# A change to a kernel

A Trainium2 kernel in raw Bass. Each change is traced through the code before it is run; then its result is given, and at the end why.

## The inputs

From the reference program:

~~~python
D_MODEL = 2048
BATCH = 1
SEQ = 256
DEPTH = 2
N_A_LAYERS = DEPTH // 2
N_B_LAYERS = DEPTH - N_A_LAYERS
HEAD_DIM = 128
ROT_DIM = HEAD_DIM // 4
ROPE_THETA = 500000.0
NORM_EPS = 1e-6
NEG_INF = -1e30
A_PATTERNS = ((128, 1), (512, 4), (2048, 16))
N_A_GROUPS = len(A_PATTERNS)
A_HEADS = 8
A_GROUP_WIDTH = A_HEADS * HEAD_DIM
A_QKV_WIDTH = N_A_GROUPS * 3 * A_GROUP_WIDTH
BAND_BLOCK = 128
B_HEADS = 8
B_QK_WIDTH = B_HEADS * 2 * HEAD_DIM
B_V_DIM = 2 * HEAD_DIM
B_V_WIDTH = B_HEADS * B_V_DIM
Q_BLOCK = 128
D_FF = 4 * D_MODEL
N_MOD = 6
kernel_name = "yoco_dilated_diffattn_adaln_trunk"
~~~

The reference program's inputs, by name, type and shape:

~~~text
x: float32 [1, 256, 2048]
c: float32 [1, 2048]
positions: int32 [1, 256]
ada_w: float32 [2, 2048, 12288]
ada_b: float32 [2, 12288]
norm_g: float32 [2, 2, 2048]
a_w_qkv: float32 [1, 2048, 9216]
a_q_gain: float32 [1, 3, 128]
a_k_gain: float32 [1, 3, 128]
a_w_o: float32 [1, 1024, 2048]
kv_ada_w: float32 [2048, 4096]
kv_ada_b: float32 [4096]
kv_norm_g: float32 [2048]
kv_w_k: float32 [2048, 2048]
kv_w_v: float32 [2048, 2048]
kv_k_gain: float32 [2, 128]
b_w_q: float32 [1, 2048, 2048]
b_q_gain: float32 [1, 2, 128]
b_lambda: float32 [1, 4, 128]
b_subln_g: float32 [1, 256]
b_w_o: float32 [1, 2048, 2048]
mlp_w1: float32 [2, 2048, 8192]
mlp_w2: float32 [2, 8192, 2048]
~~~

## The kernel

This version passes the check below. Parts that the changes do not touch are left out, as marked.

~~~python
import math
from contextlib import ExitStack
import numpy as np
import concourse.bass as bass
from concourse import mybir
P = 128
SEQ = 256
T = SEQ // P
D = 2048
KT = D // P
NC = 512
PK = 2
PIECES = KT // PK
QK = 4
SLOTS = 6
ADA_SLOTS = 2
HD = 128
HEADS_A = 8
GROUPS = 3
# ... lines 20 to 23 left out
NEG = -1e30
SCALE = float(HD) ** -0.5
LAM_INIT = 0.8 - 0.6 * math.exp(-0.3)
LAYERS = 2
MAPS = 4
# ... lines 29 to 47 left out
    def up(self, k=1):
        self.n += k
        return self.n
# ... lines 51 to 58 left out
def cols(i, size):
    return slice(i * size, (i + 1) * size)
def after(*lists, first=0):
    return [(c, j) for c, js in enumerate(lists, first) for j in js]
# ... lines 63 to 83 left out
def trunk(nc, gate_rows, x_in, vecs_in, pos_in, gain_rot_in, gain_cols_in, subg_in, lamb_in, ada_in, bias_cols_in, w_in, out):
    ctx = ExitStack()
    with ctx:
        def sb(name, shape, dt=F32):
            return ctx.enter_context(nc.sbuf_tensor(name, shape, dt))
# ... lines 89 to 108 left out
        masks = sb("masks", [P, 4, 3 * P], BF16)
# ... lines 110 to 120 left out
        cos8 = sb("cos8", [P, T * MAPS, ROT])
        sin8 = sb("sin8", [P, T * MAPS, 2, HALF])
# ... lines 123 to 132 left out
        m8 = sb("m8", [P, 8])
# ... lines 134 to 160 left out
        qT = sb("qT", [P, 16, T * P])
        kT = sb("kT", [P, MAPS, T * P])
        vv = sb("vv", [P, T, NC])
        sm = sb("sm", [P, MAPS, 3 * P])
        rot = sb("rot", [P, 2, T * MAPS, ROT])
        residue_i = sm[:, 0, 0:2 * P].bitcast(I32)
        dist = sm[:, 1, 0:P].bitcast(I32)
        residue = sm[:, 2, 0:P].bitcast(BF16)
        cols_in = sm[:, 3, 0:P]
        ada_start = [ada_raw[:, 0, :], ada_raw[:, 1, :],
                     *(qT[:, a * 8:(a + 1) * 8, :].rearrange("p a b -> p (a b)") for a in range(2))]
        main = [[ctx.enter_context(nc.psum_tensor(f"main{p}{t}", [P, NC], F32)) for t in range(T)] for p in range(2)]
        tr = [ctx.enter_context(nc.psum_tensor(f"tr{b}", [P, NC], F32)) for b in range(2)]
        sc = ctx.enter_context(nc.psum_tensor("sc", [P, NC], F32))
        ov = ctx.enter_context(nc.psum_tensor("ov", [P, NC], F32))
# ... lines 176 to 206 left out
        sc_full, sc_free = sem("sc_full"), sem("sc_free")
        ov_full, ov_free = sem("ov_full"), sem("ov_free")
# ... lines 209 to 224 left out
        def _(sp):
# ... lines 226 to 245 left out
            def chunk(ch, pieces=PIECES, ada=(), then={}):
                for j in range(pieces):
                    weight_piece()
                    if (ch, j) in ada:
                        ada_piece()
                    if j in then:
                        then[j]()
# ... lines 253 to 280 left out
            for g in range(GROUPS):
# ... lines 282 to 315 left out
        def _(pe):
# ... lines 317 to 323 left out
            def gemm(par, pairs, hi, lo, side=None, ready=None):
                claim_main(par)
                for j in range(pairs):
# ... lines 327 to 331 left out
                    for k in range(PK):
                        kt = PK * j + k
                        wc = slice(k * NC, (k + 1) * NC)
                        for t in range(T):
                            acc_ps, tc = main[par][t], slice(t * P, (t + 1) * P)
# ... lines 337 to 423 left out
            def build(pairs=PIECES, source=None, modulate=True, ahead=4, between=0):
# ... lines 425 to 442 left out
                        pe.wait_ge(tr_free[j % 2], first[j % 2] + j // 2 + 2 + late)
                for _ in range(ahead):
                    transposes()
                return {j: [transposes] for j in range(pairs - ahead)}, ready
            def qk_transposes():
                pe.wait_ge(roped, n["roped"].up())
                for t in range(T):
                    claim_tr(t)
# ... lines 451 to 465 stand in the diff
                    pe.wait_ge(ready, n[name].up())
                    claim_tr(i)
                    for c in range(3):
                        last = pe.transpose(tr[i][:, c * P:(c + 1) * P], sm[:, m, c * P:(c + 1) * P], ident[:, :])
                    last.then_inc(pt_full, 1)
                return step
            def pv(i, width, at, v0, rows=vv):
                a, b = ov[:, at:at + width], ov[:, at + width:at + 2 * width]
# ... lines 474 to 480 left out
            def pv_pair(pair, par, back, later=(0, 0)):
                def step():
                    pe.wait_ge(ov_free, n["ov"].up())
                    values_ready(par, back)
                    for i in range(2):
                        wait_pt(i, later[i])
                        last = pv(i, HD, 2 * HD * i, (2 * pair + i) * HD)
                    last.then_inc(ov_full, 1)
                return step
            def pv_ahead(pair):
                def step():
                    pe.wait_ge(ov_free, n["ov"].up())
                    for i in range(2):
                        wait_pt(i)
                        last = pv(i, HD, 2 * HD * i, (2 * pair + i) * HD, v_ahead)
                    last.then_inc(ov_full, 1)
                return step
            def pv_head(h, back, later=0):
                def step():
                    pe.wait_ge(ov_free, n["ov"].up())
                    values_ready(1, back)
                    wait_pt(h, later)
                    pv(h, 2 * HD, 0, h * 2 * HD).then_inc(ov_full, 1)
# ... lines 504 to 514 stand in the diff
                for other in others:
                    for j, steps in other.items():
                        side[j] = side.get(j, []) + list(steps)
                return side
            def all_of(*sides):
                for side in sides:
                    for j in sorted(side):
                        for step in side[j]:
                            step()
            head_claim = {}
            def head_transposes(j, source=None):
                def step():
                    claim_tr(j % 2)
                    head_claim[j] = n[f"tr{j % 2}"].n
                    if source is None:
                        pe.wait_ge(staged, n["staged"].up())
                        last = pair_transposes(j % 2, lambda k, t: stx[:, j % 2, (t * PK + k) * P:(t * PK + k + 1) * P])
                    else:
                        last = pair_transposes(j % 2, lambda k, t: source(PK * j + k, t))
                    last.then_inc(hT_full, 1)
                return step
            def first_two(pairs, early, side, by_pair=False):
                order = [(c, j) for c in range(2) for j in range(early)]
                order += [(c, j) for j in range(early, pairs) for c in range(2)] if by_pair else [
                    (c, j) for c in range(2) for j in range(early, pairs)]
                for i, (c, j) in enumerate(order):
# ... lines 541 to 567 left out
            def first_piece(j, part):
# ... lines 569 to 577 left out
                banks = (main[0], main[1], (sc, ov), tr)[part]
# ... lines 579 to 608 left out
            def first_group():
                gemm(0, *h, side={1: [qk_transposes], 5: [qk_transposes]})
                scores_, values_ = attn_a(0, 1)
                gemm(1, *h, side=also(scores_, qk))
                scores_ahead, values_late = attn_a(1, 0)
                gemm(0, *h, side=also(values_, qk))
                gemm(1, *h, side=also(scores_ahead, qk))
                gemm(0, *h, side=also({0: values_late[0], 1: [pv_ahead(0)], 2: values_late[2], 3: [pv_ahead(1)]}, qk))
            def group(g, last):
                if g == 1:
                    gemm(1, *h)
                else:
                    gemm(1, *h, side=also(attn_a(1, 1)[1], qk))
                    gemm(0, *h, side=qk)
                    gemm(1, *h)
                scores_, values_ = attn_a(0, 1)
                gemm(0, *h, side=also(scores_, qk))
# ... lines 626 to 642 stand in the diff
            gemm(0, PIECES // 2, hT_hi, hT_lo)
            gemm_leave(1, PIECES // 2, hT_hi, hT_lo)
            def mlp(final):
                gemm_arrive(0)
                def hidden():
                    pe.wait_ge(read_out[0], n["ro0"].n + 1)
                    for kp in range(2):
                        claim_tr(kp)
# ... lines 651 to 685 left out
                gemm(ch % 2, *h, side=qk)
            kept_split = n["split"].n
            n["split"].up(PIECES)
            gemm(0, *h, side=qk, ready=lambda j: pe.wait_ge(hT_split, kept_split + j + 1))
            gemm(1, *h, side=qk)
            def heads(kt, t):
                return head_out[:, kt // 2, t, (kt % 2) * P:(kt % 2 + 1) * P]
            for u in range(1, 4):
# ... lines 694 to 701 stand in the diff
                    pe.wait_ge(ov_free, n["ov"].n + j - 6)
# ... lines 703 to 712 stand in the diff
            gemm_leave(1, *h)
            mlp(True)
        @block.scalar
        def _(act):
            n = Counts()
            def split():
                n["w"].up()
                fills, s = divmod(n["w"].n - 1, SLOTS)
                act.wait_ge(raw_in[s], 16 * (fills + 1))
                act.activation(w_hi[:, s, :], w_raw[:, s, :], ACT.Copy).then_inc(hi_done, 1)
            def chunk(pieces, side=None):
                for j in range(pieces + 1):
                    for step in (side or {}).get(j, ()):
                        step()
                    if j < pieces:
                        split()
# ... lines 729 to 733 left out
            def qk_stats(par, back=4, places=None):
                def step():
                    ended(back)
                    for t in range(T):
                        for m in range(MAPS):
                            i = t * MAPS + m
                            square = places[t][:, m * P:(m + 1) * P] if places else st_b[:, i * P:(i + 1) * P]
                            last = act.activation(square, main[par][t][:, m * P:(m + 1) * P],
                                                  ACT.Square, accum_out=ssq[:, i:i + 1])
                    chained(last)
                    act.activation(rms[:, :], ssq[:, :], ACT.Sqrt, bias=eps_t[:, :], scale=1.0 / HD).then_inc(rms_done, 1)
                return step
            def qk_scale(par):
                def step():
                    act.wait_ge(rstd_done, n["rstd"].up())
                    act.wait_ge(qk_full, n["qk"].n)
                    for t in range(T):
                        for m in range(MAPS):
                            i = t * MAPS + m
# ... lines 753 to 758 left out
            def move_tile0(dst, first, kinds=1):
                def step():
                    n["qk"].up(2)
                    act.wait_ge(qk_full, n["qk"].n - 1)
                    source = tr[0][:, :].rearrange("p (m n) -> p m n", m=MAPS)
                    for c in range(kinds):
                        last = act.activation(dst[:, c::kinds, 0:P], source[:, c::kinds, :], ACT.Copy,
                                              scale=gain_cols[:, first + c:first + c + 1])
                    last.then_inc(tr_free[0], 1)
                return step
            def values(par, back=4):
                def step():
                    ended(back)
                    act.activation(vv[:, 0, :], main[par][0][:, :], ACT.Copy)
                    act.activation(vv[:, 1, :], main[par][1][:, :], ACT.Copy).then_inc(read_out[par], 1)
                return step
            def exps():
                def step():
                    act.wait_ge(smx_done, n["smx"].up())
                    act.activation(corr8[:, :], diff8[:, :], ACT.Exp)
                    for m in range(MAPS):
                        act.activation(sm[:, m, 0:P], sm[:, m, 0:P], ACT.Exp, bias=neg8[:, 2 * m:2 * m + 1],
                                       accum_out=d8[:, 2 * m:2 * m + 1])
                        act.activation(sm[:, m, P:3 * P], sm[:, m, P:3 * P], ACT.Exp, bias=neg8[:, 2 * m + 1:2 * m + 2],
                                       accum_out=d8[:, 2 * m + 1:2 * m + 2]).then_inc(p_done, 1)
                return step
            def exps_of(head):
                def step():
                    act.wait_ge(smx_done, n["smx"].up())
                    for m in (2 * head, 2 * head + 1):
                        act.activation(sm[:, m, 0:P], sm[:, m, 0:P], ACT.Exp, bias=neg8[:, 2 * m:2 * m + 1],
                                       accum_out=d8[:, 2 * m:2 * m + 1])
                        act.activation(sm[:, m, P:3 * P], sm[:, m, P:3 * P], ACT.Exp, bias=neg8[:, 2 * m + 1:2 * m + 2],
                                       accum_out=d8[:, 2 * m + 1:2 * m + 2]).then_inc(p_done, 1)
                return step
            def move_pt():
# ... lines 795 to 797 left out
            def sub_stats():
                act.wait_ge(ov_full, n["ov"].up())
                act.activation(st_b[:, 0:2 * HD], ov[:, 0:2 * HD], ACT.Square, accum_out=ssv[:, 0:1])
                chained(act.activation(st_b[:, 2 * HD:4 * HD], ov[:, 2 * HD:4 * HD], ACT.Square, accum_out=ssv[:, 1:2]))
                act.activation(rmsv[:, :], ssv[:, :], ACT.Sqrt, bias=eps_t[:, :],
                               scale=1.0 / (2 * HD)).then_inc(sub_rms, 1)
            def squares(c):
                if n["sq"].n:
                    act.wait_ge(x_sq, n["sq"].n)
                for t, bank in enumerate((sc, ov)):
                    last = act.activation(bank[:, :], xs[:, t, cols(c, NC)], ACT.Square, accum_out=ssx[:, t, c:c + 1])
# ... lines 809 to 811 left out
                def step():
                    act.wait_ge(x_done, n["x"].up())
                    squares(c)
# ... lines 815 to 818 left out
            def first_values():
                ended(7)
                act.activation(vv[:, 0, :], sc[:, :], ACT.Copy).then_inc(sc_free, 1)
                act.activation(vv[:, 1, :], ov[:, :], ACT.Copy).then_inc(ov_free, 1)
# ... lines 823 to 834 left out
            def high(j, sections, first=False, back=4):
                bank = tr[j % 2]
                def step():
# ... lines 838 to 841 left out
                    source = bank[:, :]
                    if sections:
# ... lines 844 to 849 left out
                        for k in range(PK):
                            g_col, s_col = (modc[:, x, PK * j + k:PK * j + k + 1] for x in sections)
                            part = slice(k * T * P, (k + 1) * T * P)
                            rows = xnT[:, PK * j + k, :] if first else bank[:, part]
# ... lines 854 to 877 left out
                def step():
                    act.wait_ge(den_inv, j)
                    for t in range(T):
                        for k in range(PK):
                            m = PK * j + k
                            last = act.activation(stx[:, j % 2, (t * PK + k) * P:(t * PK + k + 1) * P],
                                                  group_out[:, m, t, :], ACT.Copy, scale=rden[:, m * T + t:m * T + t + 1])
                    last.then_inc(staged, 1)
# ... lines 886 to 888 left out
            def tile_root(t):
                def step():
# ... lines 891 to 893 left out
                    act.activation((sc, ov)[t][:, :], xs[:, t, cols(3, NC)], ACT.Square,
# ... lines 895 to 926 left out
            def tables():
# ... lines 928 to 930 left out
                for t in range(T):
                    ang = small[:, t * HALF:(t + 1) * HALF].unsqueeze(1)
                    mag = small[:, (T + t) * HALF:(T + t + 1) * HALF].unsqueeze(1)
                    maps = slice(t * MAPS, (t + 1) * MAPS)
                    act.activation(sin8[:, maps, 0, :], ang.to_broadcast([P, MAPS, HALF]), ACT.Sin, scale=-1.0)
                    act.activation(sin8[:, maps, 1, :], ang.to_broadcast([P, MAPS, HALF]), ACT.Sin)
                    last = act.activation(cos8[:, maps, :].rearrange("p m (h e) -> p (m h) e", h=2),
                                          mag.to_broadcast([P, 2 * MAPS, HALF]), ACT.Sin, bias=hpi_t[:, :], scale=-1.0)
# ... lines 939 to 950 left out
            q4, k4 = qT[:, 0:MAPS, :], kT[:, :, :]
# ... lines 952 to 967 left out
            def first_group():
                chunk(PIECES, {0: [qk_stats(0, 3, unread)], 1: [qk_scale(0)], 2: [first_ahead],
                               5: [move_tile0(q4, 0), qk_stats(1, 6, unread)], 6: [qk_scale(1)], 7: [first_values],
                               8: [move_tile0(k4, GROUPS)]})
                chunk(PIECES, {4: [qk_stats(0)], 5: [qk_scale(0)], 8: [move_tile0(q4, 0), exps()]})
                chunk(PIECES, {4: [qk_stats(1), move_pt], 5: [qk_scale(1)], 6: [move_pt], 8: [move_tile0(k4, GROUPS)]})
                chunk(PIECES, {4: [qk_stats(0)], 5: [qk_scale(0)], 8: [move_tile0(q4, 1), exps()]})
                chunk(PIECES, {4: [qk_stats(1), move_pt], 5: [qk_scale(1)], 6: [move_pt], 8: [move_tile0(k4, GROUPS + 1)]})
            def group(g, last):
                if g > 1:
                    chunk(PIECES, {4: [qk_stats(0), move_pt], 5: [qk_scale(0)], 6: [move_pt], 8: [move_tile0(q4, g)]})
                    chunk(PIECES, {4: [qk_stats(1)], 5: [qk_scale(1)], 8: [move_tile0(k4, GROUPS + g)]})
                chunk(PIECES, {4: [values(0)]})
                chunk(PIECES, {4: [qk_stats(1)], 5: [qk_scale(1)], 8: [move_tile0(q4, g), exps()]})
                chunk(PIECES, {4: [qk_stats(0), move_pt], 5: [qk_scale(0)], 6: [move_pt],
                               8: [move_tile0(k4, GROUPS + g)]})
# ... lines 984 to 986 left out
            for g in range(1, GROUPS):
                group(g, g == GROUPS - 1)
            heads = [high(j, None, back=SLOTS) for j in range(PIECES)]
            chunk(PIECES // 2, {3: heads[0:2], 4: [values(1), exps(), move_pt]})
            chunk(PIECES // 2, {2: [move_pt, stage_heads(2)], 3: [heads[2], stage_heads(3)], 4: [heads[3]]})
# ... lines 992 to 1010 left out
                    def step():
                        ended(4)
                        if n["turned"].n > 1:
                            act.wait_ge(mid_split, n["turned"].n - 1)
                        n["turned"].up()
                        for f in range(2):
                            last = act.activation(sta[:, half % 2, cols(f, T * P)],
                                                  (main[0], main[1], tr)[half_banks(i, half)][f][:, 0:T * P], ACT.Copy)
                        last.then_inc(copied, 1)
                    return step
                def mid_turned(half):
                    def step():
                        values = sta[:, half % 2, :]
                        act.wait_ge(summed, n["summed"].up())
                        act.activation(values, values, ACT.Relu).then_inc(relu_done, 1)
                        act.wait_ge(relu_done, n["relu"].up())
                        act.activation(values, values, ACT.Square).then_inc(squared, 1)
                        act.wait_ge(squared, n["squared"].up())
                        act.activation(mid_hi[:, cols(half, PK), :], values.rearrange("p (k n) -> p k n", k=PK),
                                       ACT.Copy).then_inc(hi_part, 1)
# ... lines 1031 to 1047 left out
            for ch in range(4):
                chunk(PIECES, {4: [qk_stats(1 - ch % 2)], 5: [qk_scale(1 - ch % 2)],
                               8: [move_tile0(qT[:, (ch - 1) * MAPS:ch * MAPS, :], 8, 2)]} if ch
                      else arrive([], (S_SCALE_T1, S_SHIFT_T1)))
            side = {j + 1: [kept_high(j, (S_SCALE_KV, S_SHIFT_KV))] for j in range(PIECES)}
            side[4].append(qk_stats(1, places=(sc, ov)))
            side[5].append(qk_scale(1))
            side[8].append(move_tile0(qT[:, 3 * MAPS:4 * MAPS, :], 8, 2))
            chunk(PIECES, side)
            n["ov"].up(4 * GROUPS)
            chunk(PIECES, {4: [qk_stats(0)], 5: [qk_scale(0)], 8: [move_tile0(k4, 6, 2)]})
            for u in range(1, 4):
                chunk(PIECES, {4: [values(1)], 7: [exps_of(0)], 8: [exps_of(1)]})
                chunk(PIECES, {4: [qk_stats(0), move_pt], 5: [qk_scale(0)], 6: [sub_stats],
                               8: [move_tile0(k4, 6, 2), sub_stats]})
            chunk(PIECES, {3: heads[0:2], 4: [values(1), exps_of(0), exps_of(1)], 5: heads[2:4], 6: heads[4:6], 8: [move_pt]})
            chunk(PIECES, {1: [sub_stats], 2: [sub_stats], 4: [heads[6]], 5: [heads[7]]})
# ... lines 1065 to 1068 left out
        def _(dve):
# ... lines 1070 to 1079 left out
            def dot(piece, section, kt):
                out = gate_cols[:, section - GATE, kt:kt + 1] if section >= GATE else modc[:, section, kt:kt + 1]
                gain = vec[:, V_G + GAIN_OF[section], kt:kt + 1] if section in GAIN_OF else 1.0
                dve.tensor_tensor_reduce(piece, piece, c_row[:, :], gain, biasc[:, section, kt:kt + 1], ALU.mult, ALU.add,
# ... lines 1084 to 1099 left out
            def chunk(ch, pieces, side=None, ada=()):
                for j in range(pieces + 1):
                    for step in (side or {}).get(j, ()):
                        step()
                    if j < pieces:
                        split()
                        if (ch, j) in ada:
                            ada_piece()
            def settled():
                chained(dve.memset(scratch[:, :], 0.0))
            def invert_rms():
                dve.wait_ge(rms_done, n["rms"].up())
                dve.reciprocal(rstd[:, :], rms[:, :]).then_inc(rstd_done, 1)
            def rope(first, kinds=1):
                def step():
# ... lines 1115 to 1119 left out
                    chained(dve.tensor_tensor(by_kind, by_kind,
                                              gain.to_broadcast([P, T * MAPS // kinds, kinds, ROT]), ALU.mult))
# ... lines 1122 to 1124 left out
                    dve.tensor_tensor(rotary, rot[:, 0], rot[:, 1], ALU.add).then_inc(roped, 1)
                return step
            def move_tile1(dst, first, kinds=1):
                def step():
                    dve.wait_ge(qk_full, n["qk"].up(2))
                    source = tr[1][:, :].rearrange("p (m n) -> p m n", m=MAPS)
                    for c in range(kinds):
                        last = dve.tensor_scalar(dst[:, c::kinds, P:2 * P], source[:, c::kinds, :],
# ... lines 1133 to 1146 stand in the diff
                    dve.wait_ge(sc_free, n["sc"].n + 1)
                    chained(dve.tensor_tensor(mn8[:, :], m8[:, :], m_old[:, quad, :], ALU.max))
                    dve.tensor_scalar(neg8[:, :], mn8[:, :], -1.0, None, ALU.mult)
                    chained(dve.tensor_tensor(diff8[:, :], m_old[:, quad, :], mn8[:, :], ALU.subtract))
                    dve.tensor_copy(m_old[:, quad, :], mn8[:, :]).then_inc(smx_done, 1)
                return step
            def negate_max(head):
                def step():
                    dve.wait_ge(sc_free, n["sc"].n + 1)
                    dve.tensor_scalar(neg8[:, cols(head, 4)], m8[:, cols(head, 4)], -1.0, None,
                                      ALU.mult).then_inc(smx_done, 1)
                return step
            def move_pt():
                dve.wait_ge(pt_full, n["pt"].up(2))
                dve.tensor_copy(pT[:, 1, :], tr[1][:, 0:3 * P]).then_inc(tr_free[1], 1)
            def den_update():
                chained(dve.tensor_tensor(den[:, 1, :], den[:, 1, :], corr8[:, :], ALU.mult))
                chained(dve.tensor_tensor(den[:, 1, :], den[:, 1, :], d8[:, :], ALU.add))
# ... lines 1165 to 1168 left out
            def merge(quad, pair, den_too=True):
                def step():
                    dve.wait_ge(ov_full, n["ov"].up())
                    if pair == 1 and den_too:
                        chained(dve.tensor_tensor(den[:, quad, :], den[:, quad, :], corr8[:, :], ALU.mult))
                        dve.tensor_tensor(den[:, quad, :], den[:, quad, :], d8[:, :], ALU.add)
                    for i in range(2):
                        for t in range(T):
                            m = 2 * pair + i
                            o = group_out[:, quad * MAPS + m, t, :]
                            last = dve.scalar_tensor_tensor(
                                out=o, in0=o, scalar=corr8[:, 2 * m + t:2 * m + t + 1],
                                in1=ov[:, (i * T + t) * HD:(i * T + t + 1) * HD], op0=ALU.mult, op1=ALU.add)
                    last.then_inc(ov_free, 1)
                return step
            def mix(h):
                def step():
# ... lines 1186 to 1188 left out
                    tiles = [(t, slice(0, P) if t == 0 else slice(P, 3 * P)) for t in range(T)]
                    dve.tensor_scalar(r[:, 1, :], r[:, 1, :], lam[:, 5:6], None, ALU.mult)
                    for t, c in tiles:
                        last = dve.tensor_scalar(sm[:, 2 * h, c], sm[:, 2 * h, c], r[:, 0, t:t + 1], None, ALU.mult)
                    chained(last)
                    for t, c in tiles:
                        last = dve.scalar_tensor_tensor(out=sm[:, 2 * h, c], in0=sm[:, 2 * h + 1, c],
                                                        scalar=r[:, 1, t:t + 1], in1=sm[:, 2 * h, c],
                                                        op0=ALU.mult, op1=ALU.add)
                    last.then_inc(mix_done, 1)
                return step
            def sub_norm(head):
                def step():
                    dve.wait_ge(sub_rms, n["sub"].up())
                    chained(dve.reciprocal(rstdv[:, :], rmsv[:, :]))
                    chained(dve.tensor_scalar(rstdv[:, :], rstdv[:, :], 1.0 - LAM_INIT, None, ALU.mult))
                    for t in range(T):
                        last = dve.scalar_tensor_tensor(
                            out=head_out[:, head, t, :], in0=ov[:, t * 2 * HD:(t + 1) * 2 * HD],
                            scalar=rstdv[:, t:t + 1], in1=subg[:, :], op0=ALU.mult, op1=ALU.mult)
                    last.then_inc(ov_free, 1)
# ... lines 1210 to 1214 left out
            def pair(j, keep=False, first=False):
                def step():
                    dve.wait_ge(hi_part, n["hi"].up())
                    if not (keep or first):
                        dve.memset(marks[:, j:j + 1], 0.0).then_inc(tr_free[j % 2], 1)
                    low(j, stb[:, j % 2, :], hT_split)
                    if keep:
                        dve.tensor_copy(xnT[:, PK * j:PK * (j + 1), :].rearrange("p k n -> p (k n)"),
                                        tr[j % 2][:, :]).then_inc(tr_free[j % 2], 1)
# ... lines 1224 to 1226 left out
                def step():
                    dve.tensor_copy(xnT[:, cols(quad, 2 * PK), cols(t, P)],
                                    tr[u % 2][:, :].rearrange("p (k n) -> p k n", n=P)).then_inc(tr_free[u % 2], 1)
                return step
            def kept_low(j):
                def step():
                    dve.wait_ge(hi_part, n["hi"].up())
                    low(j, stb[:, j % 2, :], hT_split)
                return step
            def low_of_heads(j):
                def step():
                    dve.wait_ge(hi_part, n["hi"].up())
                    low(j, tr[j % 2][:, :], tr_free[j % 2])
                return step
            def sum_x():
                dve.wait_ge(x_sq, n["sq"].up(4))
                chained(dve.tensor_tensor(pairx[:, :, :], ssx[:, :, 0:2], ssx[:, :, 2:4], ALU.add))
                dve.tensor_tensor(sumx[:, :], pairx[:, :, 0], pairx[:, :, 1], ALU.add).then_inc(x_sum, 1)
            def sum_part():
                dve.wait_ge(x_sq, n["sq"].up(3))
                chained(dve.tensor_tensor(sumx[:, :], ssx[:, :, 0], ssx[:, :, 1], ALU.add))
                chained(dve.tensor_tensor(sumx[:, :], sumx[:, :], ssx[:, :, 2], ALU.add))
                dve.tensor_scalar(partx[:, :], sumx[:, :], 1.0 / D, EPS, ALU.mult, ALU.add).then_inc(x_sum, 1)
            def tile_recip(t):
                def step():
                    dve.wait_ge(x_rms, n["xr"].up())
                    dve.reciprocal(rstdx[:, t:t + 1], rmsx[:, t:t + 1]).then_inc(x_rstd, 1)
                    dve.wait_ge(x_rstd, n["xr"].n)
# ... lines 1255 to 1257 left out
                def step():
                    dve.wait_ge(hT_full, n["hT"].n + u - 1)
                    dve.tensor_scalar(stx[:, u % 2, :], xs[:, t, cols(quad, NC)], rstdx[:, t:t + 1], None,
                                      ALU.mult).then_inc(staged_v, 1)
# ... lines 1262 to 1264 left out
                def step():
                    for j in (2 * quad, 2 * quad + 1):
                        dve.wait_ge(hi_part, n["hi"].up())
                        if j % 2 and not keep:
                            dve.memset(marks[:, u:u + 1], 0.0).then_inc(tr_free[u % 2], 1)
                        part = hT_hi[:, PK * j:PK * (j + 1), cols(t, P)]
                        dve.tensor_tensor(hT_lo[:, PK * j:PK * (j + 1), cols(t, P)],
                                          stb[:, u % 2, cols(j % 2, PK * P)].rearrange("p (k n) -> p k n", k=PK),
                                          part.bitcast(F32), ALU.subtract).then_inc(hT_split, 1)
                return step
            def leave(t, back=0):
                def step():
                    if t == 0:
                        dve.wait_ge(tile_done, n["tile"].up())
                    else:
                        ended(back)
                    settled()
                    scaled_y = dve.tensor_tensor(sta[:, t, :], main[1][t][:, :], gate[:, 3, :], ALU.mult)
                    chained(scaled_y)
                    if t == 1:
                        dve.sem_inc(read_out[1], 1)
                    xc = xs[:, t, cols(3, NC)]
                    dve.tensor_tensor(xc, xc, sta[:, t, :], ALU.add).then_inc((x_half, x_done)[t], 1)
                return step
            def arrive(keep=False, soon=False):
# ... lines 1290 to 1293 left out
                early = [sum_part, leave(0), tile_recip(0), stage_unit(0)]
                if soon:
                    early = [leave(0), sum_part, tile_recip(0), stage_unit(0)]
                side = {0: early if soon else [],
                        2: [*([] if soon else early), units[0], leave(1, 2), *kept[0]],
                        3: [units[1], tile_recip(1), stage_unit(2), *kept[1], counted],
                        4: [units[2], *kept[2], units[3], *kept[3]]}
                for j in range(HOLD, PIECES):
                    side[j + 1] = [pair(j, keep=keep)]
# ... lines 1303 to 1313 left out
            def update(c, back=4, fresh=False):
                def step():
# ... lines 1316 to 1323 left out
                    for t in range(T):
                        xc = xs[:, t, cols(c, NC)]
                        last = dve.tensor_tensor(xc, xc, stb[:, t, :], ALU.add)
# ... lines 1327 to 1344 left out
            chained(dve.tensor_scalar(c_act[:, :], c_act[:, :], 1.0, None, ALU.add))
# ... lines 1346 to 1348 left out
            for g, low_bits in enumerate((3, 15)):
                last = dve.tensor_scalar(residue_i[:, g * P:(g + 1) * P], dist[:, :], low_bits, None, ALU.bitwise_and)
            chained(last)
            dve.tensor_scalar(residue[:, :], residue_i[:, :], 0.0, NEG, ALU.is_gt, ALU.mult).then_inc(residue_done, 1)
            dve.wait_ge(bias_in, 16)
            for section, g in GAIN_OF.items():
                last = dve.scalar_tensor_tensor(out=biasc[:, section, :], in0=biasc[:, section, :], scalar=1.0,
                                                in1=vec[:, V_G + g, :], op0=ALU.add, op1=ALU.mult)
# ... lines 1357 to 1361 left out
            for free in read_out:
                dve.sem_inc(free, 1)
            def angles():
                dve.wait_ge(small_in, 16 * 2)
                lm = st_a[:, 0:NC].rearrange("p (a b) -> p a b", a=4)
                dve.tensor_tensor_reduce(gate_flat[:, 0:P], lm[:, 0, :], lm[:, 1, :], 1.0, 0.0, ALU.mult, ALU.add, lam[:, 0:1])
                dve.tensor_tensor_reduce(gate_flat[:, P:2 * P], lm[:, 2, :], lm[:, 3, :], 1.0, 0.0, ALU.mult, ALU.add,
# ... lines 1369 to 1375 left out
                chained(dve.tensor_scalar(turns[:, :], ang, 1.0 / (2 * math.pi), magic, ALU.mult, ALU.add))
                chained(dve.tensor_scalar(turns[:, :], turns[:, :], -magic, None, ALU.add))
                c1 = 6.28125
                c2 = round((2 * math.pi - c1) * 2 ** 20) / 2 ** 20
                for part in (c1, c2, 2 * math.pi - c1 - c2):
                    chained(dve.scalar_tensor_tensor(out=ang, in0=turns[:, :], scalar=-part, in1=ang, op0=ALU.mult,
                                                     op1=ALU.add))
# ... lines 1383 to 1385 left out
            for j in range(PIECES):
# ... lines 1387 to 1389 left out
                else:
                    pair(j - 1, first=True)()
# ... lines 1392 to 1398 left out
                if j == 2:
                    dve.wait_ge(lam_exp, 1)
                    chained(dve.tensor_tensor(lam[:, 4:5], lam[:, 3:4], lam[:, 2:3], ALU.subtract))
                    chained(dve.tensor_scalar(lam[:, 5:6], lam[:, 4:5], -LAM_INIT, None, ALU.add))
            pair(PIECES - 1, first=True)()
            dve.sem_inc(lo_done, FIRST_CHUNKS * PIECES - FIRST_SPLIT)
            n["w"].up(FIRST_CHUNKS * PIECES - FIRST_SPLIT)
            for _ in range(FIRST_SPLIT):
                split()
            n["hT"].up(PIECES + PIECES // 2)
            q4, k4 = qT[:, 0:MAPS, :], kT[:, :, :]
            def invert_den(quad):
                def step():
                    settled()
# ... lines 1413 to 1431 stand in the diff
                    qkv_chunk(0, {4: [move_pt, invert_rms], 5: [rope(g), merge(1, 0)], 6: [move_pt],
# ... lines 1433 to 1455 stand in the diff
            chunk(3, PIECES // 2, {4: [update(2)]}, ADA_WO)
            def mlp(ada, first_ada):
                chunk(0, PIECES, arrive(soon=bool(ada)))
                def mid_rows():
                    for kp in range(2):
                        dve.wait_ge(mid_full, n["mid"].up())
                        dve.wait_ge(hi_part, n["hi"].up())
                        dve.tensor_tensor(mid_lo[:, cols(kp, PK), :], tr[kp][:, :].rearrange("p (k n) -> p k n", k=PK),
                                          mid_hi[:, cols(kp, PK), :].bitcast(F32), ALU.subtract).then_inc(tr_free[kp], 1)
                def sum_turned(i, half):
                    def step():
# ... lines 1467 to 1469 left out
                        for f in range(2):
                            part = sta[:, half % 2, cols(f, T * P)]
                            last = dve.tensor_tensor(part, banks[f][:, T * P:2 * T * P], part, ALU.add)
# ... lines 1473 to 1481 left out
                    def step():
                        dve.wait_ge(hi_part, n["hi"].up())
                        dve.tensor_tensor(mid_lo[:, cols(half, PK), :],
                                          sta[:, half % 2, :].rearrange("p (k n) -> p k n", k=PK),
                                          mid_hi[:, cols(half, PK), :].bitcast(F32), ALU.subtract).then_inc(mid_split, 1)
# ... lines 1487 to 1496 left out
                        chunk(c if first else 8 * (i - 1) + c, PIECES, sides[c], first_ada if first else ada)
                    if not last:
                        chunk(7 if first else 8 * (i - 1) + 7, PIECES, {4: [update(3)], 8: [sum_turned(i + 1, 0)]},
                              first_ada if first else ada)
                for i in range(4):
                    block(i, i == 3)
            mlp(ADA_MLP, ADA_GATE + ADA_FIRST)
            for ch in range(4):
# ... lines 1505 to 1511 stand in the diff
            side = {j + 1: [kept_low(j)] for j in range(PIECES)}
            n["hT"].up(PIECES)
            side[4].append(invert_rms)
            side[5].append(rope(8, 2))
            side[8].append(move_tile1(qT[:, 3 * MAPS:4 * MAPS, :], 8, 2))
            section_chunk(0, side)
# ... lines 1518 to 1530 stand in the diff
            section_chunk(11, {4: [update(2)]})
            mlp((), ADA_GATE_B)
            leave(0)()
            leave(1)()
        @block.gpsimd
        def _(pool):
            n = Counts()
            def chained(ins):
# ... lines 1539 to 1559 left out
            pool.memset(m_old[:, :, :], NEG)
            pool.memset(den[:, :, :], 0.0)
            chained(pool.memset(masks[:, :, :], 0.0))
            pool.wait_ge(residue_done, 1)
            for g in range(1, GROUPS):
                for b in range(3):
                    pool.tensor_copy(masks[:, g, b * P:(b + 1) * P], residue[:, (g - 1) * P:g * P])
            chained(pool.memset(scratch_g[:, :], 0.0))
            for g in range(4):
                for b in (0, 2):
                    last = pool.affine_select(out=masks[:, g, b * P:(b + 1) * P], in_=masks[:, g, b * P:(b + 1) * P],
                                              compare_op=ALU.is_ge, fill=NEG, base=0, pattern=[[-1, P]],
                                              channel_multiplier=1)
            last = pool.affine_select(out=masks[:, 0, P:2 * P], in_=masks[:, 0, P:2 * P], compare_op=ALU.is_ge,
                                      fill=NEG, base=0, pattern=[[1, P]], channel_multiplier=-1)
# ... lines 1575 to 1593 left out
def kernel(**inputs):
# ... lines 1595 to 1615 left out
    def first_two(rows, early, by_pair=False):
        w = rows.reshape(4, -1, P, PK * NC)
        late = w[0:2, early:]
        late = late.transpose(1, 0, 2, 3) if by_pair else late
        return np.concatenate([*w[0:2, 0:early], *late, *w[2:4]]).reshape(-1, PK * NC)
    qkv = f["a_w_qkv"][0].reshape(D, GROUPS, 3, 2, NC)
    stream = []
    for g in range(GROUPS):
# ... lines 1624 to 1663 left out
~~~

## The check

Each version is built for the chip and then run in the instruction-level simulator with its race detector on. The run must end, and the outputs must be finite and agree with the reference within bounds. A version can fail by a data race, a semaphore race, a deadlock, NaN or inf, wrong values, a read of memory that it has not written, or a refusal by the build. The simulator fills memory that was never written with NaN and refuses most reads of bytes that still belong to an earlier tile. The race detector takes semaphore waits and drains, with what follows from them, as order. Queue order serves between TensorE's matmuls and transposes, except in the row-tile case below; on another engine it does not order a compute instruction's write after an earlier compute instruction's read, whatever the distance. It also counts as data races, when nothing orders them, two engines on one PSUM bank and 32-partition quadrant, reads included; two matmuls from different row tiles of one tiling mode into one bank and quadrant; and two Pool instructions in which different Q7 cores both read or both write the same 16 partitions, the cores being counted from each operand's start partition. A wait on an engine's compute instruction covers its earlier compute instructions. Most reads of SBUF or PSUM bytes last written under another tensor's name are refused, padding included.

## Change 1, to the kernel above

~~~diff
--- before.py
+++ after.py
@@ -451,15 +451,18 @@
                     for m in range(MAPS):
                         last = pe.transpose(tr[t][:, m * P:(m + 1) * P], sta[:, t, m * P:(m + 1) * P], ident[:, :])
                     last.then_inc(qk_full, 1)
-            def scores(m, q0=0):
-                def step():
-                    if m == 0:
+            def scores(pair, q0=0):
+                def step():
+                    if pair == 0:
                         for b in range(2):
                             pe.wait_ge(tr_free[b], n[f"tr{b}"].n + 1)
                     pe.wait_ge(sc_free, n["sc"].up())
-                    q, k = qT[:, q0 + m, :], kT[:, m, :]
-                    pe.matmul(sc[:, 0:P], q[:, 0:P], k[:, 0:P], start=True, stop=True)
-                    pe.matmul(sc[:, P:3 * P], q[:, P:2 * P], k[:, :], start=True, stop=True).then_inc(sc_full, 1)
+                    pe.wait_ge(ov_free, n["ov"].up())
+                    for i, bank in enumerate((sc, ov)):
+                        q, k = qT[:, q0 + 2 * pair + i, :], kT[:, 2 * pair + i, :]
+                        pe.matmul(bank[:, 0:P], q[:, 0:P], k[:, 0:P], start=True, stop=True)
+                        last = pe.matmul(bank[:, P:3 * P], q[:, P:2 * P], k[:, :], start=True, stop=True)
+                    last.then_inc(sc_full, 1)
                 return step
             def p_transposes(i, m, ready, name):
                 def step():
@@ -504,11 +507,11 @@
                 return step
             def attn_a(par, back):
                 pt = [[p_transposes(i, 2 * pair + i, p_done, "p") for i in range(2)] for pair in range(2)]
-                return ({m: [scores(m)] for m in range(MAPS)},
+                return ({2 * pair: [scores(pair)] for pair in range(2)},
                         {0: pt[0], 1: [pv_pair(0, par, back)], 2: pt[1], 3: [pv_pair(1, par, back)]})
             def attn_b(q0, back):
                 pt = [p_transposes(h, 2 * h, mix_done, "mix") for h in range(2)]
-                return ({m: [scores(m, q0)] for m in range(MAPS)},
+                return ({2 * pair: [scores(pair, q0)] for pair in range(2)},
                         {1: pt, 2: [pv_head(0, back)], 4: [pv_head(1, back, back)]})
             def also(side, *others):
                 side = {j: list(steps) for j, steps in side.items()}
@@ -626,17 +629,14 @@
                 early = {}
                 if last:
                     ahead = attn_a(1, 0)[0]
-                    early = {5: ahead[0],
-                             6: [*ahead[1], head_transposes(0), head_transposes(1)],
-                             7: ahead[2]}
+                    early = {6: [*ahead[0], head_transposes(0), head_transposes(1)], 7: ahead[2]}
                 gemm(1, *h, side=also(values_, qk, early))
                 if not last:
                     gemm(0, *h, side=attn_a(1, 1)[0])
             first_group()
             for g in range(1, GROUPS):
                 group(g, g == GROUPS - 1)
-            scores_, values_ = attn_a(1, 1)
-            scores_[3][0]()
+            values_ = attn_a(1, 1)[1]
             first_two(PIECES // 2, 2, {1: values_[0], 2: values_[1] + values_[2],
                                        3: [head_transposes(2), pv_pair(1, 1, 1, (1, 0))],
                                        4: [head_transposes(3)]}, by_pair=True)
@@ -694,8 +694,7 @@
                 scores_, values_ = attn_b((u - 1) * MAPS, 1)
                 gemm(0, *h, side=scores_)
                 last_unit = attn_b(3 * MAPS, 0)
-                early = {5: last_unit[0][0], 6: [*last_unit[0][1], head_transposes(0, heads), head_transposes(1, heads)],
-                         7: last_unit[0][2]} if u == 3 else {}
+                early = {6: [head_transposes(0, heads), head_transposes(1, heads)], 7: last_unit[0][0]} if u == 3 else {}
                 gemm(1, *h, side=also(values_, qk, early))
             def head_done(j):
                 def step():
@@ -703,10 +702,8 @@
                     head_transposes(j, heads)()
                 return step
             scores_, values_ = last_unit
-            scores_[3][0]()
-            pe.wait_ge(ov_free, n["ov"].n + 1)
             first_two(PIECES, 6, {0: [head_transposes(2, heads), head_transposes(3, heads)],
-                                  1: [head_transposes(4, heads), head_transposes(5, heads)],
+                                  1: [*scores_[2], head_transposes(4, heads), head_transposes(5, heads)],
                                   4: values_[1], 6: [pv_head(0, 1)], 7: [pv_head(1, 1)],
                                   9: [head_done(6)], 10: [head_done(7)]})
             gemm(0, *h)
@@ -1133,14 +1130,15 @@
                                                  gain_cols[:, first + c:first + c + 1], None, ALU.mult)
                     last.then_inc(tr_free[1], 1)
                 return step
-            def mask_scores(m, mask):
+            def mask_scores(pair, mask):
                 def step():
                     dve.wait_ge(sc_full, n["sc"].up())
                     dve.memset(scratch[:, :], 0.0)
-                    for t, c in ((0, slice(0, P)), (1, slice(P, 3 * P))):
-                        last = dve.tensor_tensor_reduce(sm[:, m, c], sc[:, c], mask[:, c], SCALE, NEG, ALU.add,
-                                                        ALU.max, m8[:, 2 * m + t:2 * m + t + 1])
-                    last.then_inc(sc_free, 1)
+                    for bank, m, free in ((ov, 2 * pair + 1, ov_free), (sc, 2 * pair, sc_free)):
+                        for t, c in ((0, slice(0, P)), (1, slice(P, 3 * P))):
+                            last = dve.tensor_tensor_reduce(sm[:, m, c], bank[:, c], mask[:, c], SCALE, NEG, ALU.add,
+                                                            ALU.max, m8[:, 2 * m + t:2 * m + t + 1])
+                        last.then_inc(free, 1)
                 return step
             def running_max(quad):
                 def step():
@@ -1413,19 +1411,19 @@
                     dve.reciprocal(rden[:, quad * 8:(quad + 1) * 8], den[:, quad, :]).then_inc(den_inv, 1)
                 return step
             def first_group():
-                sc4 = [mask_scores(m, masks[:, 0, :]) for m in range(MAPS)]
+                sc4 = [mask_scores(m, masks[:, 0, :]) for m in range(2)]
                 chunk((0, 2), PIECES, {1: [invert_rms], 3: [rope(0)], 5: [move_tile1(q4, 0), invert_rms],
                                        6: [rope(GROUPS)], 8: [move_tile1(k4, GROUPS)]}, ADA_QKV)
-                chunk((0, 3), PIECES, {4: [invert_rms, sc4[0]], 5: [rope(0), sc4[1]], 6: [sc4[2]], 7: [sc4[3]],
+                chunk((0, 3), PIECES, {4: [invert_rms, sc4[0]], 5: [rope(0)], 6: [sc4[1]],
                                        8: [move_tile1(q4, 0), running_max(0)]}, ADA_QKV)
                 chunk((0, 4), PIECES, {4: [move_pt, invert_rms], 5: [rope(GROUPS), merge(0, 0)], 6: [move_pt],
                                        7: [merge(0, 1)], 8: [move_tile1(k4, GROUPS)]}, ADA_QKV)
-                chunk((1, 0), PIECES, {4: [invert_rms, sc4[0]], 5: [rope(1), sc4[1]], 6: [sc4[2]], 7: [sc4[3]],
+                chunk((1, 0), PIECES, {4: [invert_rms, sc4[0]], 5: [rope(1)], 6: [sc4[1]],
                                        8: [move_tile1(q4, 1), running_max(1)]}, ADA_QKV)
                 chunk((1, 1), PIECES, {4: [move_pt, invert_rms], 5: [rope(GROUPS + 1), merge(1, 0)], 6: [move_pt],
                                        7: [merge(1, 1)], 8: [move_tile1(k4, GROUPS + 1)]}, ADA_QKV)
             def group(g, last):
-                sc4 = [mask_scores(m, masks[:, g, :]) for m in range(MAPS)]
+                sc4 = [mask_scores(m, masks[:, g, :]) for m in range(2)]
                 def qkv_chunk(c, side):
                     chunk((g, c), PIECES, side, ADA_QKV)
                 if g > 1:
@@ -1433,23 +1431,23 @@
                                   7: [merge(1, 1)], 8: [move_tile1(q4, g)]})
                     qkv_chunk(1, {4: [invert_rms], 5: [rope(GROUPS + g)], 8: [move_tile1(k4, GROUPS + g)]})
                 qkv_chunk(2, {})
-                qkv_chunk(3, {4: [invert_rms, sc4[0]], 5: [rope(g), sc4[1]], 6: [sc4[2]], 7: [sc4[3]],
+                qkv_chunk(3, {4: [invert_rms, sc4[0]], 5: [rope(g)], 6: [sc4[1]],
                               8: [move_tile1(q4, g), running_max(0)]})
                 qkv_chunk(4, {4: [move_pt, invert_rms], 5: [rope(GROUPS + g), merge(0, 0)], 6: [move_pt],
                               7: [merge(0, 1)], 8: [move_tile1(k4, GROUPS + g), *([invert_den(0)] if last else [])]})
                 if not last:
-                    qkv_chunk(5, {4: [sc4[0]], 5: [sc4[1]], 6: [sc4[2]], 7: [sc4[3]], 8: [running_max(1)]})
+                    qkv_chunk(5, {4: [sc4[0]], 6: [sc4[1]], 8: [running_max(1)]})
             dve.wait_ge(consts, 4)
             dve.wait_ge(gain_in, 16 * 3)
             first_group()
             group(1, False)
             group(GROUPS - 1, True)
-            sc4 = [mask_scores(m, masks[:, GROUPS - 1, :]) for m in range(MAPS)]
+            sc4 = [mask_scores(m, masks[:, GROUPS - 1, :]) for m in range(2)]
             lows = [low_of_heads(j) for j in range(PIECES)]
             def all_exps():
                 dve.wait_ge(p_done, 2 * MAPS * GROUPS)
-            chunk(0, PIECES // 2, {1: [sc4[0]], 2: [sc4[1]], 3: [sc4[2], *lows[0:2]],
-                                   4: [sc4[3], running_max(1), all_exps, den_update, move_pt]})
+            chunk(0, PIECES // 2, {2: [sc4[0]], 3: lows[0:2],
+                                   4: [sc4[1], running_max(1), all_exps, den_update, move_pt]})
             chunk(1, PIECES // 2, {1: [merge(1, 0, False), merged, move_pt],
                                    2: [lows[2], merge(1, 1, False), merged], 4: [lows[3]]})
             chunk(2, PIECES // 2, {2: [update(0, 3, fresh=True)], 4: [update(1)]})
@@ -1505,7 +1503,7 @@
                 chunk(ch, PIECES, {4: [invert_rms], 5: [rope(8, 2)],
                                    8: [move_tile1(qT[:, (ch - 1) * MAPS:ch * MAPS, :], 8, 2)]} if ch else
                       arrive(True), ADA_Q)
-            causal = [mask_scores(m, masks[:, 3, :]) for m in range(MAPS)]
+            causal = [mask_scores(m, masks[:, 3, :]) for m in range(2)]
             kv_ada = [(c - 4, j) for c, j in ADA_Q] + ADA_V
             def section_chunk(ch, side):
                 chunk(ch, PIECES, side, kv_ada)
@@ -1518,13 +1516,11 @@
             n["p"].up(2 * MAPS * GROUPS)
             section_chunk(1, {4: [invert_rms], 5: [rope(6, 2)], 8: [move_tile1(k4, 6, 2)]})
             for u in range(1, 4):
-                side = {4: [causal[0]], 5: [causal[1], negate_max(0)], 6: [causal[2]], 7: [causal[3], negate_max(1)],
-                        8: [mix(0)]}
+                side = {4: [causal[0], negate_max(0)], 6: [causal[1], negate_max(1)], 8: [mix(0)]}
                 section_chunk(2 * u, side)
                 section_chunk(2 * u + 1, {1: [mix(1)], 4: [move_pt, invert_rms], 5: [rope(6, 2)],
                                           6: [sub_norm(2 * u - 2)], 8: [move_tile1(k4, 6, 2), sub_norm(2 * u - 1)]})
-            section_chunk(8, {1: [causal[0]], 2: [causal[1], negate_max(0)], 3: [causal[2], *lows[0:2]],
-                              4: [causal[3], negate_max(1)], 5: [*lows[2:4], mix(0)], 6: [*lows[4:6], mix(1)],
+            section_chunk(8, {3: [causal[0], negate_max(0), *lows[0:2]], 4: [causal[1], negate_max(1)], 5: [*lows[2:4], mix(0)], 6: [*lows[4:6], mix(1)],
                               8: [move_pt]})
             section_chunk(9, {1: [sub_norm(6)], 2: [sub_norm(7)], 4: [lows[6]], 5: [lows[7]]})
             section_chunk(10, {2: [update(0, fresh=True)], 4: [update(1)]})
~~~

### Trace

1. Hunks in order.
   - PE `scores(pair, q0)`: one step fills both `sc` (even map) and `ov` (odd map). It claims `sc_free` and `ov_free` and increments `sc_full` once per pair. `pair == 0` still waits on `tr_free[b]` at `n[tr b].n + 1`.
   - `attn_a`, `attn_b`: score keys become {0, 2}.
   - PE `group`, last group: scores(0) at side 6 before two head transposes, scores(1) at 7. The loose `scores_[3][0]()` goes.
   - PE B layer, u == 3: head transposes 0 and 1 at side 6, `last_unit[0][0]` at 7. `scores_[3][0]()` and `pe.wait_ge(ov_free, n["ov"].n + 1)` are removed, and `scores_[2]` goes to position 1 of `first_two`.
   - DVE `mask_scores(pair)`: reads `ov` then `sc`, and increments `ov_free`, then `sc_free`.
   - DVE schedules: two mask steps per unit, with chunk 8 side 3 now `[causal[0], negate_max(0), *lows[0:2]]`.

2. Counts on `sc` and `ov`. `first_values` gives one increment to each of `sc_free` and `ov_free`. Scores claim 1 then needs 1 on both. The DVE returns both per pair, so scores pair 1 needs 2 and gets it from mask 0. The next `pv_pair` claims `ov` at 3 and gets it from mask 1. Merges return 4 and 5. The next unit's scores claim `ov` at 5, which merge(·, 1) provides. Claims and releases stay one to one.

3. Does `running_max` read `m8` too early? It waits `sc_free >= n["sc"].n + 1`. After two masks that is 2 + 1 = 3, and `sc_free` is 1 + 2 = 3. The `sc` half is issued last, and a wait on an engine's compute instruction covers its earlier compute instructions, so the `ov` maxima are covered as well. `negate_max(head)` reads `cols(head, 4)`, the four columns of pair `head`; the same wait covers them.

4. PSUM. Could the PE write `ov` while another engine reads it? The matmuls wait on both free semaphores before either bank is touched, and `last.then_inc(sc_full, 1)` follows all four. Queue order between matmuls makes that increment cover both banks; the Trainium skill states that matmuls complete in program order. The second `start=True` in a bank clears bits only, and the first region is already a complete product. 128 + 256 fp32 columns fit the 512 of a bank. On ACT, `sub_stats` waits on `ov_full`, which scores do not increment, so ACT's count with `n["ov"].up(4 * GROUPS)` stays right.

5. Ordinary unit, `gemm(0, side=scores_)`: scores(0) at 0 waits for the k transposes of the preceding chunk to be moved, `move_tile0`/`move_tile1` at side 8. Scores(1) at 2 waits for mask 0 at DVE side 4. DVE splits run ahead by up to six slots, and side 4 needs only four splits of that chunk, so it is reachable.

6. Last A group. PE side 6 runs scores(0), then `head_transposes(0)` and `(1)`. Scores(0) waits on `tr_free` before the head claims are made, so its target is the release by the k moves at DVE side 8 of that chunk. Its `ov` claim is met by `merge(0, 1)` at DVE side 7. Scores(1) at 7 needs mask 0, at side 2 of the next DVE chunk, before `lows[0:2]` at side 3. Mask 0 needs only scores(0), already issued. That order closes. `sc4[1]` at side 4 then needs scores(1), which PE runs without any further claim of `tr`.

7. B layer, u == 3. What did the removed `ov_free` wait protect? Heads 4 and 5, read by `head_transposes(4, heads)` and `(5, heads)`. Now scores(0) at side 7 claims `ov` after `pv_head(1)`, which needs `sub_norm(5)` released. This covers head 5 before those reads.

8. Same place, the `tr` waits. PE side 6 issues `head_transposes(0, heads)` and `(1, heads)`. Each runs `claim_tr(j % 2)` and records `head_claim[j] = n[f"tr{j % 2}"].n`. Let `n["tr0"].n` be N and `n["tr1"].n` be M after them. Side 7 then runs scores(0): `if pair == 0: for b in range(2): pe.wait_ge(tr_free[b], n[f"tr{b}"].n + 1)`. The targets are N + 1 and M + 1. The body of `claim_tr` is left out. The wait's use elsewhere fixes its meaning: in ordinary units it is the printed wait tying score reads of `kT` to the k moves, whose last instructions increment `tr_free[0]` and `tr_free[1]`. Thus n + 1 is the release of the latest claim. Here that latest claim is the head transposes'.

9. Who releases them? `low_of_heads(j)` waits `hi_part` and runs `low(j, tr[j % 2][:, :], tr_free[j % 2])`, reading the bank and passing its free semaphore. `lows[0:2]` stand in `section_chunk(8, {3: [causal[0], negate_max(0), *lows[0:2]], ...})`. The DVE reaches `causal[0]` first, and its first line is `dve.wait_ge(sc_full, n["sc"].up())`. That increment comes only from the matmuls of scores(0).

10. Could another increment break this? `move_tile1(k4, ...)` and `move_tile0(k4, ...)` at side 8 of chunk 7 release the earlier qk claims, not those of the heads. The next DVE and ACT `move_pt` need `pt_full` from later PE steps. ACT can run `heads[0:2]` at side 3 and raise `hi_part`, but part of `high` is left out. A release there would free a bank that `low_of_heads` still reads and would double the count of its own release. In the old order scores(0) stood at side 5, before the head claims, and so did not depend on `lows`. The A group in step 6 keeps that order; this place does not.

11. The cycle: PE at side 7 waits for `tr_free` from `lows[0]`; DVE at side 3 of chunk 8 waits in `causal[0]` for `sc_full` from PE. Neither wait depends on timing. Sides 1 and 2 of chunk 8 are now empty, so nothing in them releases `tr`.

12. Remaining: `scores_[2]` in `first_two` has pair 1 and no `tr` wait, and would take mask 0's release. `head_done` uses `n["ov"].n + j - 6` after both `pv_head` claims, so heads 6 and 7 map to their own releases. No fault there.

13. Weighing: bank sharing and counts close. The reordered scores(0) behind the head transposes forms a circular wait on every schedule, and no race or wrong value is seen before it. The forecast is a deadlock in the B layer's last unit. The residual doubt is the unprinted `claim_tr` and `low`.

Verdict before the run: it deadlocks (chance of passing: 5 in 100).

### Result

The version deadlocked.

~~~text
DeadlockException: Deadlock detected!
simulate(): machine quiescent with 30 timeline(s) still parked — deadlock:
  core 0 I-10070: parked on SemWait { wait: SyncWait { sync_type: semaphore, id: 125, ant_name: Some("tr_free0"), wait_mode: sem_ge_imm, wait_value: Some(55), wait_reg: None }, receive_overhead_ns: 12 }
  core 0 I-1524: parked on SemWait { wait: SyncWait { sync_type: semaphore, id: 108, ant_name: Some("mm_done"), wait_mode: sem_ge_imm, wait_value: Some(519), wait_reg: None }, receive_overhead_ns: 0 }
  core 0 I-16865: parked on SemWait { wait: SyncWait { sync_type: semaphore, id: 158, ant_name: Some("smx_done"), wait_mode: sem_ge_imm, wait_value: Some(13), wait_reg: None }, receive_overhead_ns: 8 }
  core 0 I-20497: parked on SemWait { wait: SyncWait { sync_type: semaphore, id: 137, ant_name: Some("sc_full"), wait_mode: sem_ge_imm, wait_value: Some(19), wait_reg: None }, receive_overhead_ns: 7 }
[cut]
~~~

## Trying a fix

Steps 8 to 11 found it. PE parks on `tr_free0` 55 in `scores(0)`, DVE on `sc_full` 19 in `causal[0]`, ahead of `lows[0]`; `smx_done` 13 and, likely, `mm_done` 519 follow. `scores(0)` must precede the head claims, as in step 6. The list is cut.

~~~diff
--- before.py
+++ after.py
@@ -695,5 +695,5 @@
                 gemm(0, *h, side=scores_)
                 last_unit = attn_b(3 * MAPS, 0)
-                early = {6: [head_transposes(0, heads), head_transposes(1, heads)], 7: last_unit[0][0]} if u == 3 else {}
+                early = {6: [*last_unit[0][0], head_transposes(0, heads), head_transposes(1, heads)]} if u == 3 else {}
                 gemm(1, *h, side=also(values_, qk, early))
             def head_done(j):
~~~

`scores(0)` now targets the k moves' release, and its `ov` claim is met by `sub_norm(5)`; both stand at DVE side 8 of chunk 7. Then `causal[0]` passes, `lows[0:2]` free `tr`, and `scores_[2]` precedes `head_transposes(4, heads)`. No count changes. The risk is that side 6 waits for side 8, which needs all eight splits; the A group waits alike and ran. A race hidden behind the deadlock remains possible, but none is visible. Chance of passing: 87 in 100.

The patched version passed the check.

The run confirms that the moved line cures the fault; a chip did not run the patched version. Both banks still serve each pair. The head transposes now also wait for the `ov` release that `scores(0)` takes, so that freedom is given up. The forecast's "both stand at DVE side 8 of chunk 7" is half wrong: bank 0's `tr` release comes from ACT's `move_tile0`, at ACT side 8. No other printed place needs mending.

## Why change 1 failed

The code decides the case: a step may not wait for a release that is queued behind its own result. In `scores`, `n[f"tr{b}"].n + 1` is read when the step runs, so its meaning follows the step's place. Before the change `scores(0)` stood at side 5, ahead of both head claims. A chip would hang too: the Trainium skill's page on debugging hangs lists unsatisfiable semaphore waits as a cause.

The trace in hindsight. The forecast of a deadlock was right. Steps 8, 9 and 11 decided it.

Steps 8 to 10 rested on the left-out bodies of `claim_tr`, `low` and `high`. The result settles the doubt in step 10: no other increment released the bank, since the run parks there. ACT had passed `heads[0:2]`, because its wait in `exps_of(0)` comes after them. Step 5's "run ahead by up to six slots" also leans on unprinted waits; the patched version ends without deadlock there. Step 6's "the release by the k moves at DVE side 8" is half wrong, as the forecast of the fix was: bank 0 is released by ACT's `move_tile0`, at ACT side 8. The order that step 6 finds still closes.

To carry over. When a step that waits for the release of a bank's latest claim is moved, check whether another claim of that bank now stands before it on the same queue, and whether the engine giving that release first waits for the moved step's result.
